# A change to a kernel

A Trainium2 kernel in raw Bass. Each change is traced through the code before it is run; then its result is given, and at the end why.

## The inputs

From the reference program:

~~~python
D_MODEL = 1024
BATCH = 1
SEQ = 512
DEPTH = 2
N_MIXERS = 3
POOL_WINDOWS = (2, 4, 8, 16)
POOL_GROUPS = len(POOL_WINDOWS)
POOL_GROUP_DIM = D_MODEL // POOL_GROUPS
SGU_CHUNK = 128
SGU_WIDTH = D_MODEL
SGU_HEAD_DIM = 128
SGU_HEADS = SGU_WIDTH // SGU_HEAD_DIM
MLA_HEADS = 16
MLA_Q_LORA = 256
MLA_KV_LORA = 128
MLA_NOPE = 128
MLA_ROPE = 64
MLA_V = 128
ROPE_THETA = 10000.0
Q_BLOCK = 128
D_FF = 4 * D_MODEL
RMS_EPS = 1e-6
LN_EPS = 1e-5
MAX_POS_OFFSET = 4096
N_POOL_LAYERS = len(range(0, DEPTH, N_MIXERS))
N_SGU_LAYERS = len(range(1, DEPTH, N_MIXERS))
N_MLA_LAYERS = len(range(2, DEPTH, N_MIXERS))
DEPTH_2 = 1
HEAD_DIM = 64
D_ATTN = D_MODEL // 2
D_RWKV = D_MODEL - D_ATTN
N_Q_HEADS = D_ATTN // HEAD_DIM
N_KV_HEADS = max(1, N_Q_HEADS // 4)
Q_PER_KV = N_Q_HEADS // N_KV_HEADS
D_KV = N_KV_HEADS * HEAD_DIM
WINDOW = 128
BLOCK = 128
N_BUCKETS = 32
MAX_DISTANCE = 128
N_RWKV_HEADS = D_RWKV // HEAD_DIM
LORA_DECAY = 64
LORA_ICLR = 64
LORA_GATE = 128
def setup_inputs(seed=0):
    out = dict(first_inputs(seed))
    for name, value in second_inputs(seed + 1).items():
        if name != "x":
            out[name + "_2"] = value
    return out
def setup_inputs(seed=0):
    import zlib
    import numpy as np
    out = dict(_drawn_inputs(seed))
    spreads = {}
    factors = {'sgu_ln_g': 2.818,
     'sgu_ln_b': 8.0,
     'norm_mix_post_2': 3.461,
     'norm_ffn_pre_2': 3.413,
     'norm_ffn_post_2': 4.987,
     'sinks_2': 8.0,
     'ln_x_g_2': 4.145,
     'ln_x_b_2': 4.465,
     'conv_b_2': 3.446}
    for name, (base, spread) in spreads.items():
        noise = np.random.default_rng([zlib.crc32(name.encode()), seed]).standard_normal(out[name].shape)
        drawn = base * np.exp(spread * noise) if base else spread * noise
        out[name] = __import__('jax').numpy.asarray(drawn.astype(out[name].dtype))
    for name, factor in factors.items():
        out[name] = (out[name] * factor).astype(out[name].dtype)
    return out
~~~

## The kernel

This version passes the check below. Parts that the changes do not touch are left out, as marked.

~~~python
import math
from contextlib import ExitStack
import numpy as np
import concourse.bass as bass
from concourse import mybir
F32 = mybir.dt.float32
FR = mybir.dt.float32r
ACT = mybir.ActivationFunctionType
ALU = mybir.AluOpType
AX = mybir.AxisListType.X
P = 128
D = 1024
DT = D // P
T = 512
DFF = 4096
POOL_WINDOWS = (2, 4, 8, 16)
RMS_EPS = 1e-6
# ... lines 18 to 26 left out
VEC_AT = {}
_at = 0
for _name, _rows in VECS:
    VEC_AT[_name] = _at
# ... lines 31 to 40 left out
def constants():
    r = np.arange(P)
    row, col = r[:, None], r[None, :]
# ... lines 44 to 70 left out
SLABS = {"mlp0": 0, "sgu_in": 32, "sgu_out": 40, "mlp1": 44, "proj": 76, "w_out": 86, "ffn": 90}
N_SLABS = 138
GROUPS = {"mlp0": 0, "sgu_in": 12, "sgu_out": 16, "mlp1": 18, "proj": 30, "w_out": 35, "ffn": 37}
PROJ_TILES = ((18, 19, 10, 11), (12, 13, 4, 5), (0, 1, 2, 3), (6, 7, 8, 9), (14, 15, 16, 17))
UNITS = 8
LOOKED_AHEAD = 1
def emptied_by():
# ... lines 78 to 84 stand in the diff
        table.append([])
        for e in tiles:
# ... lines 87 to 101 left out
WIDE = wide_uses()
WIDE_AT = {use: x for x, use in enumerate(WIDE)}
WIDE_EMPTIER = {"values": "act", "scores": "dve", "pair_b": "dve", "pair_k": "dve", "rows": "act", "probs": "act",
                "gate": "act", "bonus": "dve", "attn": "act"}
WIDE_EMPTIED = [(WIDE_EMPTIER[name], sum(WIDE_EMPTIER[n] == WIDE_EMPTIER[name] for n, _ in WIDE[:x + 1]))
                for x, (name, _) in enumerate(WIDE)]
ADA_RING = 4
# ... lines 109 to 119 stand in the diff
    "act": ("silu_made", "table_made", "bs_copied", "v_rooted", "second_rooted", "scale_copied", "first_copied", "decay_copied", "rates_copied", "keys_squared",
            "key_norms_rooted", "o_squared", "o_rooted"),
# ... lines 122 to 136 left out
class Tally:
    def __init__(self, sem):
        self.sem, self.n = sem, 0
    def on(self, ins):
        ins.then_inc(self.sem, 1)
        self.n += 1
        return self.n
class Places:
    def __init__(self, nc):
        def keep(name, shape, dt=F32):
            return nc.alloc_sbuf_tensor(name, shape, dt)
        self.xT = keep("xT", [P, DT, T])
# ... lines 149 to 152 left out
        self.gain = keep("gain", [P, 48])
        self.rstd_diag = keep("rstd_diag", [P, 4, P])
        self.rstd_rows = keep("rstd_rows", [P, 4])
        self.scale_rows = keep("scale_rows", [P, 2, 4])
        self.tmp = keep("tmp", [P, 2, T])
        self.sink = keep("sink", [P, 8])
        self.c_act = keep("c_act", [P, DT])
# ... lines 160 to 165 stand in the diff
            def place(name, shape, dt=F32):
                return stack.enter_context(nc.sbuf_tensor(name, shape, dt, side=side) if side
                                           else nc.sbuf_tensor(name, shape, dt))
            return stack, place
        def rings(n):
            stack, place = stage(self)
# ... lines 172 to 175 left out
        s, place = stage(self)
# ... lines 177 to 187 left out
        early, place = stage(self)
        self.h_hi = place("h_hi", [P, DT, T], FR)
        self.h_lo = place("h_lo", [P, DT, T], FR)
        s, place = stage(self)
# ... lines 192 to 197 left out
        s, place = stage(self)
# ... lines 199 to 210 left out
        s, place = stage(self)
# ... lines 212 to 215 left out
        s, place = stage(self)
        self.lora = place("lora", [P, T])
        self.scale = place("scale", [P, T])
        s.close()
        mixer, place = stage(self, "right")
        self.ar = place("ar", [P, 4, 2, T])
        self.kkT = place("kkT", [P, 4, T])
        self.vvT = place("vvT", [P, 4, T])
        self.bT = place("bT", [P, 4, T])
        self.gT = place("gT", [P, 4, T])
        self.bonus = place("bonus", [P, 4, T])
# ... lines 227 to 233 left out
        s, place_s = stage(self, "right")
# ... lines 235 to 239 left out
        self.bias = place_brief("bias", [P, 8, 256])
# ... lines 241 to 243 left out
        late, place = stage(self)
        self.attnT = place("attnT", [P, 4, T])
        self.o_rows = place("o_rows", [P, 4, 8, 64])
        s, place_s = stage(self)
# ... lines 248 to 270 left out
        m_parts, place = stage(self)
        self.m_hi = place("m_hi", [P, DT, T], FR)
        self.m_lo = place("m_lo", [P, DT, T], FR)
        s, place_s = stage(self)
        self.o_sq = place_s("o_sq", [P, 4, 8, 64])
        self.gs = place_s("gs", [P, 2, 4, 8])
# ... lines 277 to 283 stand in the diff
        late.close()
        mixer.close()
        ring = rings(2)
        s, place = stage(self)
        self.f_hi = place("f_hi", [P, DT, T], FR)
# ... lines 289 to 305 stand in the diff
        return hi[:, s % 2], lo[:, s % 2]
    def block(self, u):
# ... lines 308 to 311 left out
    def col(self, name, k):
        return self.vec[:, VEC_AT[name] + k:VEC_AT[name] + k + 1]
    def modv(self, layer, part, k):
        a = 54 * layer + 8 * part + k
        return self.mod[:, a:a + 1]
# ... lines 317 to 324 stand in the diff
    if norm in ADDED_ON_POOL:
        return "pool_added", 7 * ADDED_ON_POOL.index(norm) + k
    return "dve_added", sum(additions(n) for n in ADDED_ON_DVE[:ADDED_ON_DVE.index(norm)]) + k
def slab_sources(t):
    def block(w, k, cols):
        return w[512 * k:512 * k + 512, cols].rearrange("(k p) n -> p k n", p=P)
    def linear(w, kslabs, groups, k0=0):
# ... lines 332 to 336 left out
    def ffn():
        up, down = t["w_ffn_up_2"], t["w_ffn_down_2"]
        out = []
        for half in range(2):
# ... lines 341 to 377 left out
def sync_program(sy, t, out, m, sem):
    sy.dma_start(m.const[:, 0:P], t["const"][:, 0:P]).then_inc(sem("ident_in"), 16)
    sy.dma_start(m.vec_rows[:, :, :], t["vecs"].rearrange("(j p) n -> p j n", p=P)).then_inc(sem("vec_in"), 16)
# ... lines 381 to 390 left out
    for s, parts in enumerate(slab_sources(t)):
        if s == SLABS["w_out"]:
            blocks_in(sy, t, m, sem)
        if s >= 2:
            sy.wait_ge(sem("hi_made"), s - 1)
            sy.wait_ge(sem("lo_made"), s - 1)
        if len(parts) == 1:
            (cols, src), = parts
            for k in (0, 2):
                sy.dma_start(m.raw[:, s % 2, k:k + 2, cols], src[:, k:k + 2]).then_inc(sem(f"raw_in{s % 2}"), 16)
        else:
            for cols, src in parts:
                sy.dma_start(m.raw[:, s % 2, :, cols], src).then_inc(sem(f"raw_in{s % 2}"), 16)
        if s == SLABS["w_out"]:
# ... lines 405 to 415 stand in the diff
        engine, count = EMPTIED[group][n]
        te.wait_ge(sem(f"{engine}_emptied"), count)
    def slab(s, group, hi, lo, first, last, before_k=None, before_n=None, weights_stationary=True, k_outer=False, after_n=None):
# ... lines 419 to 421 left out
        order = [(n, k) for k in range(4) for n in range(4)] if k_outer else [(n, k) for n in range(4) for k in range(4)]
# ... lines 423 to 441 left out
    def norm_mean(norm, squares):
        name, count = added(norm, additions(norm))
        te.wait_ge(sem(name), count)
        apart = norm in LAST_APART
        for j in range(4):
            mm = te.matmul(bank[:, 4, j:j + 1], squares[:, 3, P * j:P * j + P], m.mean_ones[:, 0:1], start=j == 0, stop=not apart,
                           skip_group_check=True)
        if apart:
            te.wait_ge(sem("squared"), 8 * norm + 8)
# ... lines 451 to 463 stand in the diff
        te.matmul(m.rstd_bank, ones[:, :], m.rstd_diag[:, :, :].rearrange("p j t -> p (j t)"),
                  start=True, stop=True).then_inc(sem("spread"), 1)
    def normed(norm, k):
        te.wait_ge(sem("normed_hi"), 8 * NORMED[norm] + k + 1)
        te.wait_ge(sem("normed_lo"), 8 * NORMED[norm] + k + 1)
# ... lines 469 to 471 left out
        mm = te.transpose(bank[:, 7, P * j:P * j + P], m.vec_rows[:, j], ident)
# ... lines 473 to 524 left out
                te.wait_ge(sem("x_mixed"), 2 * g - 1 + n)
# ... lines 526 to 538 left out
    def mlp(layer, norm, next_norm, u_hi, u_lo, sq, beside=None):
        s0, g0 = SLABS[f"mlp{layer}"], GROUPS[f"mlp{layer}"]
        norm_spread(norm)
        for half in range(2):
            for g in range(4):
                group, s = g0 + 6 * half + g, s0 + 16 * half + 2 * g
                for k in range(2):
                    def before_n(n):
# ... lines 547 to 549 left out
                            te.wait_ge(sem("x_mixed"), 8)
                    def before_k(kk):
# ... lines 552 to 554 left out
            for g in range(2):
                group, s = g0 + 6 * half + 4 + g, s0 + 16 * half + 8 + 4 * g
                for k in range(4):
                    def before_n(n):
                        emptied(group - 1, n)
                    def before_k(kk):
# ... lines 561 to 585 left out
    def two_slabs(name, g, hi, lo, before_k=None, weights_stationary=True, k_outer=False, beside=None):
        group, s = GROUPS[name] + g, SLABS[name] + 2 * g
        for k in range(2):
            def before_n(n):
# ... lines 590 to 681 left out
    def blocks(part):
# ... lines 683 to 686 left out
        for j in (2 * part, 2 * part + 1):
            tok = slice(P * j, P * j + P)
# ... lines 689 to 695 left out
    for place in range(5):
        group, s = GROUPS["proj"] + place, SLABS["proj"] + 2 * place
        for k in range(2):
            def before_n(n):
                emptied(group - 1, n)
            def before_k(kk):
# ... lines 702 to 723 left out
        n, half = divmod(it, 2)
# ... lines 725 to 731 left out
        mm.then_inc(sem("wide_full"), 1)
# ... lines 733 to 738 left out
        mm.then_inc(sem("wide_full"), 1)
    def values(it):
        n, half = divmod(it, 2)
        te.wait_ge(sem("wide_emptied_act"), WIDE_EMPTIED[WIDE_AT["probs", it]][1])
# ... lines 743 to 754 left out
        mm.then_inc(sem("wide_full"), 1)
    def pair(name, u, stationary):
        j, i0, slot = m.block(u)
        tok = slice(P * j, P * j + P)
# ... lines 759 to 762 left out
        mm.then_inc(sem("wide_full"), 1)
    def rows(u):
        j, i0, slot = m.block(u)
        tok = slice(P * j, P * j + P)
        b = wide("rows", u)
        te.wait_ge(sem("kend_made"), u + 1)
# ... lines 769 to 773 left out
        mm.then_inc(sem("wide_full"), 1)
    def key_values(u):
        slot = m.block(u)[2]
        te.wait_ge(sem("wide_emptied_dve"), WIDE_EMPTIED[WIDE_AT["pair_k", u]][1])
        te.wait_ge(sem("wide_emptied_act"), WIDE_EMPTIED[WIDE_AT["rows", u]][1])
# ... lines 779 to 789 left out
            te.wait_ge(sem("pt_made"), u)
# ... lines 791 to 852 left out
        te.wait_ge(sem("pt_made"), u + 1)
        before = 2 * u if c else 2 * (u - 2) + 1
# ... lines 855 to 874 left out
        mm.then_inc(sem("wide_full"), 1)
# ... lines 876 to 880 left out
        mm.then_inc(sem("wide_full"), 1)
# ... lines 882 to 885 left out
        mm.then_inc(sem("wide_full"), 1)
# ... lines 887 to 896 left out
    for u in range(UNITS):
# ... lines 898 to 920 left out
        step(u, 0)
# ... lines 922 to 927 stand in the diff
            mm = te.transpose(bank[:, 4 + i, P * j:P * j + P], m.o_rows[:, j].rearrange("p h d -> p (h d)")[:, P * i:P * i + P], ident)
# ... lines 929 to 932 left out
    for g in range(2):
        group, s = GROUPS["w_out"] + g, SLABS["w_out"] + 2 * g
        for k in range(2):
            def before_n(n):
# ... lines 937 to 953 stand in the diff
            group, s = g0 + 10 * half + i, s0 + 24 * half + 2 * i
            for k in range(2):
# ... lines 956 to 962 stand in the diff
            group, s = g0 + 10 * half + 8 + g, s0 + 24 * half + 16 + 4 * g
            for k in range(4):
                def before_n(n):
                    emptied(group - 1, n)
                def before_k(kk):
# ... lines 968 to 983 stand in the diff
    def split_to(until):
        for s in range(made["slabs"], min(until + 1, N_SLABS)):
# ... lines 986 to 989 left out
            se.activation(m.ring(s)[0], m.raw[:, slot], ACT.Copy).then_inc(sem("hi_made"), 1)
            made["slabs"] = s + 1
    def emptied(group, n):
        engine, count = EMPTIED[group][n]
        se.wait_ge(sem(f"{engine}_emptied"), count)
    def full(last_slab, group, n):
        if n < 3:
            se.wait_ge(sem("tile_full"), 3 * group + n + 1)
# ... lines 998 to 1006 stand in the diff
        place = squares[:, (k - 1) % 3] if k else squares[:, 3]
        se.activation(place, src, ACT.Square).then_inc(sem("squared"), 1)
    def root(norm):
        se.wait_ge(sem("meaned"), norm + 1)
        se.activation(m.rstd_rows[:, :], bank[:, 4, 0:4], ACT.Sqrt, bias=m.eps[:, 0:1]).then_inc(sem("rooted"), 1)
    def normalise_hi(norm, hi, shift=None):
        for k in range(DT):
            se.wait_ge(sem("scaled"), 8 * NORMED[norm] + k + 1)
            if shift:
                ins = se.activation(hi[:, k], m.tmp[:, k % 2], ACT.Identity, bias=shift(k))
            else:
                ins = se.activation(hi[:, k], m.tmp[:, k % 2], ACT.Copy)
            ins.then_inc(sem("normed_hi"), 1)
# ... lines 1020 to 1042 left out
        se.activation(m.h[:, k, 16:], m.tmp[:, k % 2], ACT.Identity, bias=m.modv(0, 0, k)).then_inc(sem("h_made"), 1)
# ... lines 1044 to 1046 left out
    se.wait_ge(sem("x_mixed"), 8)
# ... lines 1048 to 1052 left out
        for half in range(2):
# ... lines 1054 to 1062 left out
                    se.activation(m.tmp[:, n % 2], bank[:, n], ACT.Relu).then_inc(sem("act_emptied"), 1)
# ... lines 1064 to 1092 left out
        place = m.tmp[:, (o - 1) % 2] if o else m.first_rstd
# ... lines 1094 to 1106 left out
        s, group = SLABS["sgu_in"] + 2 * g, GROUPS["sgu_in"] + g
# ... lines 1108 to 1120 left out
            se.activation(place, bank[:, n], ACT.Gelu).then_inc(sem("act_emptied"), 1)
# ... lines 1122 to 1176 left out
        s, group = SLABS["proj"] + 2 * place, GROUPS["proj"] + place
# ... lines 1178 to 1185 left out
                se.activation(dest[o], bank[:, n], ACT.Copy, scale=0.125 if o < 4 else 1.0).then_inc(sem("act_emptied"), 1)
# ... lines 1187 to 1202 left out
    se.wait_ge(sem("spread"), NORM_FINAL + 1)
# ... lines 1204 to 1222 left out
    def wide_full(name, u):
        x = WIDE_AT[name, u]
        se.wait_ge(sem("wide_full"), x + 1)
        return 2 * (x % 2)
    def exps(it, heads):
        n, half = divmod(it, 2)
# ... lines 1229 to 1231 left out
        for i in heads:
            ins = se.activation(m.scores[:, i, j0:], m.scores[:, i, j0:], ACT.Exp, bias=sm[:, 1, i:i + 1],
                                accum_out=sm[:, 3, i:i + 1])
# ... lines 1235 to 1241 left out
        se.activation(m.p_t[:, j0:].rearrange("p q i t -> p q (i t)"), bank[:, b + j0:b + 2], ACT.Copy).then_inc(sem("wide_emptied_act"), 1)
# ... lines 1243 to 1250 left out
                      flat[:, 768:1024].rearrange("p (i h d) -> p i h d", i=2, h=2), ACT.Copy).then_inc(sem("wide_emptied_act"), 1)
# ... lines 1252 to 1255 left out
    def out_copy(u):
# ... lines 1257 to 1259 left out
        to = m.o_rows[:, j, 2 * i0:2 * i0 + 4].rearrange("p (i h) d -> p h i d", h=2)
# ... lines 1261 to 1272 left out
    se.activation(m.v_rows[:, :, :], bank[:, b].rearrange("p (n d) -> p n d", n=4), ACT.Copy).then_inc(sem("wide_emptied_act"), 1)
# ... lines 1274 to 1276 left out
    for u in range(UNITS):
# ... lines 1278 to 1291 left out
        else:
            for part in range(2):
                b = wide_full("gate", part)
                se.activation(m.gT[:, 2 * part:2 * part + 2], bank[:, b:b + 2], ACT.Copy).then_inc(sem("wide_emptied_act"), 1)
        if u % 2:
            n = u // 2
# ... lines 1298 to 1333 stand in the diff
        for i in range(8):
            s, group = s0 + 2 * i, g0 + i
            split_to(s + 2)
            for n in range(4):
# ... lines 1338 to 1341 left out
                se.activation(m.conv[:, n], bank[:, n], ACT.Identity, scale=m.col("conv_w_2", 128 + place),
                              bias=m.col("conv_b_2", place)).then_inc(sem("conv_started"), 1)
            split_to(s + 3)
            for n in range(2):
                tile = 16 * half + 2 * i + n
                emptied(group, n)
                se.activation(m.conv[:, n], m.conv[:, n], ACT.Gelu_apprx_tanh).then_inc(sem("gate_made"), 1)
                se.wait_ge(sem("f_made"), tile + 1)
                se.activation(m.u3_hi[:, 2 * i + n], m.conv[:, n], ACT.Copy).then_inc(sem("f_hi_made"), 1)
        for g in range(2):
            s, group = s0 + 16 + 4 * g, g0 + 8 + g
            for k in range(4):
# ... lines 1354 to 1369 stand in the diff
def vector_program(ve, t, m, sem):
    bank, ident = m.bank, m.ident
    own = Tally(sem("dve_step"))
# ... lines 1373 to 1385 left out
    def emptied(group, n):
        engine, count = EMPTIED[group][n]
        ve.wait_ge(sem(f"{engine}_emptied"), count)
    def inverse_and_diagonal(norm):
        ve.wait_ge(sem("rooted"), norm + 1)
        n = own.on(ve.reciprocal(m.rstd_rows[:, :], m.rstd_rows[:, :]))
        ve.wait_ge(own.sem, n)
        ve.tensor_tensor(m.rstd_diag[:, :, :], ident.unsqueeze(1).broadcast_to([P, 4, P]),
                         m.rstd_rows[:, :].unsqueeze(2).broadcast_to([P, 4, P]), ALU.mult).then_inc(sem("diag_made"), 1)
    def add_square(norm, k, squares):
        before = 8 * norm + k + 1
        ve.wait_ge(sem("squared"), before)
        if k > 1:
            name, count = added(norm, k - 1)
            ve.wait_ge(sem(name), count)
        ve.tensor_tensor(squares[:, 3], squares[:, 3], squares[:, (k - 1) % 3], ALU.add).then_inc(sem("dve_added"), 1)
    def normalise_lo(norm, src, lo, hi, gain, shift=None):
        at = 8 * NORMED[norm]
        ve.wait_ge(sem("spread"), norm + 1)
        def scale(k):
            if k >= 2:
                ve.wait_ge(sem("normed_hi"), at + k - 1)
                ve.wait_ge(sem("normed_lo"), at + k - 1)
            ve.scalar_tensor_tensor(out=m.tmp[:, k % 2], in0=src[:, k], scalar=gain(k), in1=m.rstd_bank,
                                    op0=ALU.mult, op1=ALU.mult).then_inc(sem("scaled"), 1)
        scale(0)
        for k in range(DT):
            if k + 1 < DT:
                scale(k + 1)
            ve.wait_ge(sem("scaled"), at + k + 1)
            ve.wait_ge(sem("normed_hi"), at + k + 1)
            if shift:
                ins = ve.scalar_tensor_tensor(out=lo[:, k], in0=m.tmp[:, k % 2], scalar=shift(k), in1=hi[:, k].bitcast(F32),
                                              op0=ALU.add, op1=ALU.subtract)
            else:
                ins = ve.tensor_tensor(lo[:, k], m.tmp[:, k % 2], hi[:, k].bitcast(F32), ALU.subtract)
            ins.then_inc(sem("normed_lo"), 1)
# ... lines 1423 to 1447 left out
        return ve.scalar_tensor_tensor(out=m.gain[:, at:at + 8], in0=m.mod[:, scale_at:scale_at + 8], scalar=1.0,
                                       in1=m.vec[:, norm_at:norm_at + 8], op0=ALU.add, op1=ALU.mult)
# ... lines 1450 to 1462 left out
    ve.wait_ge(sem("spread"), 1)
    for k in range(DT):
        if k >= 2:
            ve.wait_ge(sem("h_made"), k - 1)
        ve.scalar_tensor_tensor(out=m.tmp[:, k % 2], in0=m.xT[:, k], scalar=m.gain[:, k:k + 1], in1=m.rstd_bank,
                                op0=ALU.mult, op1=ALU.mult).then_inc(sem("h_scaled"), 1)
# ... lines 1469 to 1476 left out
        ve.scalar_tensor_tensor(out=m.pooled[:, 2 * g:2 * g + 2], in0=source[:, :, 16:], scalar=1.0 / POOL_WINDOWS[g], in1=hg,
                                op0=ALU.mult, op1=ALU.subtract)
        inv_count = m.cst("pool_inv", 16 * g, 16).unsqueeze(1).broadcast_to([P, 2, 16])
        ve.wait_ge(sem("h_made"), 8)
# ... lines 1481 to 1488 left out
                                    op0=ALU.mult, op1=ALU.add).then_inc(sem("x_mixed"), 1)
# ... lines 1490 to 1520 left out
    def mlp(layer, norm, next_norm, gain, shift, u_hi, u_lo, sq, beside=None):
# ... lines 1522 to 1524 left out
        for half in range(2):
# ... lines 1526 to 1530 left out
                    ve.wait_ge(sem("act_emptied"), EMPTIED[g0 + 6 * half + g][n][1])
# ... lines 1532 to 1553 left out
                                            op0=ALU.mult, op1=ALU.add).then_inc(sem("dve_emptied"), 1)
# ... lines 1555 to 1564 left out
        ve.scalar_tensor_tensor(out=m.h_lo[:, o], in0=m.xT[:, o], scalar=m.gain[:, 40 + o:41 + o], in1=m.h_hi[:, o].bitcast(F32),
                                op0=ALU.mult, op1=ALU.subtract).then_inc(sem("gained_lo"), 1)
# ... lines 1567 to 1648 left out
        s, group = SLABS["sgu_out"] + 2 * g, GROUPS["sgu_out"] + g
# ... lines 1650 to 1658 left out
                                    op0=ALU.mult, op1=ALU.add).then_inc(sem("dve_emptied"), 1)
# ... lines 1660 to 1694 left out
                                        in1=dest[o][:, 1:], op0=ALU.mult, op1=ALU.add).then_inc(sem("dve_emptied"), 1)
# ... lines 1696 to 1718 left out
    def keys_decayed():
# ... lines 1720 to 1726 left out
        for i in range(4):
            ins = ve.tensor_tensor(kk4[:, i, :, 1:], kk4[:, i, :, 1:], cum4[:, i, :, 0:63], ALU.mult)
# ... lines 1729 to 1735 left out
    def r_decayed():
        for i in range(4):
            ve.wait_ge(sem("dve_emptied"), EMPTIED[GROUPS["proj"] + 3][i][1])
            ins = ve.tensor_tensor(m.rT[:, i], m.rT[:, i], m.cum[:, i], ALU.mult)
        ins.then_inc(sem("r_decayed"), 1)
    def inverses(high, low):
# ... lines 1742 to 1744 left out
        for r in range(high, low - 1, -1):
# ... lines 1746 to 1751 left out
            ins = ve.tensor_tensor(m.y[:, 0:r, r:32], m.y[:, 0:r, r:32], part, ALU.subtract)
# ... lines 1753 to 1759 left out
        ve.tensor_tensor(m.bT[:, n], bank[:, n], m.scale[:, :], ALU.mult).then_inc(sem("dve_emptied"), 1)
# ... lines 1761 to 1764 left out
        ve.scalar_tensor_tensor(out=dest[o][:, 1:], in0=m.bT[:, n, 0:T - 1], scalar=m.col("rwkv_shift_mix_2", o - 6),
                                in1=dest[o][:, 1:], op0=ALU.mult, op1=ALU.add).then_inc(sem("first_shifted"), 1)
# ... lines 1767 to 1827 left out
    def wide_full(name, u):
# ... lines 1829 to 1872 left out
    def unit_ends(u):
        j, i0, slot = m.block(u)
        tok = slice(P * j, P * j + P)
# ... lines 1876 to 1880 left out
        for c in range(2):
            b, at = ((4, 256), (5, 256))[c]
            ins = ve.tensor_tensor(m.pt[:, :, c], m.pdiag[:, :, c], bank[:, b, at:at + 128].rearrange("p (i k) -> p i k", i=2), ALU.add)
# ... lines 1884 to 1894 left out
    for u in range(UNITS):
# ... lines 1896 to 1912 left out
        if u + 2 == UNITS:
            ve.wait_ge(sem("blocks_in"), 128)
            for i in range(4):
                ins = ve.scalar_tensor_tensor(out=m.bonus[:, i], in0=m.rT[:, i], scalar=m.col("r_k_2", i), in1=m.kkT[:, i],
# ... lines 1917 to 1939 left out
    ve.wait_ge(sem("wide_emptied_act"), WIDE_EMPTIED[WIDE_AT["gate", 1]][1])
    n = own.on(ve.tensor_tensor(m.oT[:, :, :], m.oT[:, :, :], m.bonus[:, :, :], ALU.add))
    ve.wait_ge(own.sem, n)
    ve.tensor_tensor(m.oT[:, :, :], m.oT[:, :, :], m.gT[:, :, :], ALU.mult).then_inc(sem("o_gated"), 1)
    ve.wait_ge(sem("mix_hi"), 1)
    ve.tensor_tensor(m.m_lo[:, 0:4], m.attnT[:, :, :], m.m_hi[:, 0:4].bitcast(F32), ALU.subtract).then_inc(sem("mix_lo"), 1)
# ... lines 1946 to 1971 stand in the diff
        for i in range(8):
            s, group = s0 + 2 * i, g0 + i
# ... lines 1974 to 1983 left out
            for n in range(2):
# ... lines 1985 to 1987 left out
                ve.tensor_tensor(m.conv[:, n], m.conv[:, n], m.conv[:, 2 + n], ALU.mult).then_inc(sem("f_made"), 1)
                ve.wait_ge(sem("f_made"), tile + 1)
                ve.wait_ge(sem("f_hi_made"), tile + 1)
                ve.tensor_tensor(m.u3_lo[:, 2 * i + n], m.conv[:, n], m.u3_hi[:, 2 * i + n].bitcast(F32), ALU.subtract).then_inc(sem("f_lo_made"), 1)
        for g in range(2):
            s, group = s0 + 16 + 4 * g, g0 + 8 + g
# ... lines 1994 to 2017 stand in the diff
    ge.dma_start(m.sink[:, :], t["sinks_2"].broadcast_to([P, 8])).then_inc(sem("rel_in"), 16)
    ge.dma_start(m.pool_w[:, :, :, :].rearrange("p g k n -> p (g k) n"),
                 t["pool_w"][0].rearrange("g (k p) n -> p (g k) n", p=P)).then_inc(sem("pool_w_in"), 16)
    def add_square(norm, k, squares):
        ge.wait_ge(sem("squared"), 8 * norm + k + 1)
        if k > 1:
            name, count = added(norm, k - 1)
            ge.wait_ge(sem(name), count)
        ge.tensor_tensor(squares[:, 3], squares[:, 3], squares[:, (k - 1) % 3], ALU.add).then_inc(sem("pool_added"), 1)
# ... lines 2027 to 2079 left out
    def unit_scaled(u):
# ... lines 2081 to 2086 left out
        for q, src in enumerate((m.kkT, m.bT)):
            ins = ge.tensor_tensor(m.kend[:, q].rearrange("p i (c s) -> p i c s", c=2),
                                   src[:, i0:i0 + 2, P * j:P * j + P].rearrange("p i (c s) -> p i c s", c=2),
                                   pc.unsqueeze(3).broadcast_to([P, 2, 2, 64]), ALU.mult)
        ins.then_inc(sem("kend_made"), 1)
        if u:
            ge.wait_ge(sem("pt_made"), u)
        ge.tensor_tensor(m.pdiag[:, :, :, :], m.cst("ident64").unsqueeze(1).unsqueeze(1).broadcast_to([P, 2, 2, 64]),
                         pc.unsqueeze(3).broadcast_to([P, 2, 2, 64]), ALU.mult).then_inc(sem("pdiag_made"), 1)
    ge.wait_ge(sem("slab_used"), SLABS["w_out"])
# ... lines 2097 to 2102 stand in the diff
    scalar_program(nc.scalar, t, m, sem)
    vector_program(nc.vector, t, m, sem)
# ... lines 2105 to 2111 left out
def laid_out(inputs):
# ... lines 2113 to 2117 left out
    w_in, w_out = arrays["w_in_2"].copy(), arrays["w_out_2"].copy()
# ... lines 2119 to 2142 left out
~~~

## The check

Each version is built for the chip and then run in the instruction-level simulator with its race detector on. The run must end, and the outputs must be finite and agree with the reference within bounds. A version can fail by a data race, a semaphore race, a deadlock, NaN or inf, wrong values, a read of memory that it has not written, or a refusal by the build. The simulator fills memory that was never written with NaN and refuses most reads of bytes that still belong to an earlier tile.

## Change 1, to the kernel above

~~~diff
--- before.py
+++ after.py
@@ -78,7 +78,7 @@
     mlp = (["act"] * 4 + ["dve"] * 2) * 2
     groups = [[e] * 4 for e in mlp + ["act"] * 4 + ["dve"] * 2 + mlp]
     groups += [["act" if o < 6 else "dve" for o in tiles] for tiles in PROJ_TILES]
-    groups += [["act"] * 4] * 2 + [["dve"] * 4] * 20
+    groups += [["dve"] * 4] * 22
     count = {"act": 0, "dve": 0}
     table = []
     for tiles in groups:
@@ -109,11 +109,11 @@
 ADA_ON_DVE = (0, 2, 3, 5, 6, 7, 9, 10, 11)
 ADA_ON_PE = (1, 4, 8)
 ADA1_LOADS = 24
-NORM_MIX0, NORM_MLP0, NORM_MIX1, NORM_MLP1, NORM_FINAL, NORM_POST, NORM_FFN, NORM_LAST = range(8)
+NORM_MIX0, NORM_MLP0, NORM_MIX1, NORM_MLP1, NORM_FINAL = range(5)
 ADDED_ON_POOL = (NORM_MIX0,)
-ADDED_ON_DVE = (NORM_MLP0, NORM_MIX1, NORM_MLP1, NORM_FINAL, NORM_POST, NORM_LAST)
+ADDED_ON_DVE = (NORM_MLP0, NORM_MIX1, NORM_MLP1, NORM_FINAL)
 NORM_PROJ = "proj"
-NORMED = {NORM_MLP0: 0, NORM_MIX1: 1, NORM_MLP1: 2, NORM_PROJ: 3, NORM_FFN: 4}
+NORMED = {NORM_MLP0: 0, NORM_MIX1: 1, NORM_MLP1: 2, NORM_PROJ: 3}
 MILESTONES = {
     "pe": ("vec_turned", "looked_up", "ws_turned", "bs_spread", "ws_summed", "second_meaned", "scale_spread", "decay_full", "rates_full",
             "key_norms_full", "key_norms_turned"),
@@ -160,6 +160,7 @@
         self.mean_ones = keep("mean_ones", [P, P])
         self.ones = keep("ones", [P, P])
         self.eps = keep("eps", [P, 3])
+        self.row_ms = keep("row_ms", [P, 5, 4])
         self.bank = nc.alloc_psum_tensor("bank", [P, 8, 512], F32)
         def stage(to, side=None):
             stack = ExitStack()
@@ -277,7 +278,7 @@
         self.oT = place_s("oT", [P, 4, T])
         s.close()
         s, place_s = stage(self)
-        self.mixed = place_s("mixed", [P, DT, T])
+        self.mixed = place_s("mixed", [P, 4, D])
         s.close()
         m_parts.close()
         ring.close()
@@ -289,17 +290,17 @@
         self.f_lo = place("f_lo", [P, DT, T], FR)
         self.u3_hi = place("u3_hi", [P, 16, T], FR)
         self.u3_lo = place("u3_lo", [P, 16, T], FR)
-        self.f = place("f", [P, DT, T])
+        self.f = place("f", [P, 4, D])
         self.conv = place("conv", [P, 4, T])
-        s.close()
-        s, place = stage(self)
-        self.sq_f = place("sq_f", [P, DT, T])
-        self.rows_out = place("rows_out", [P, 4, D])
+        self.last_g = place("last_g", [P, D])
         s.close()
         self.ident = self.cst("ident")
         self.rstd_bank = self.bank[:, 5]
         self.rT = self.ar[:, :, 1]
         self.kk = self.ar[:, :, 0]
+        self.x_before = self.ar[:, :, :, :].rearrange("p i a t -> p i (a t)")
+        self.x_rows2 = self.xT[:, :, :].rearrange("p (n k) t -> p n (k t)", n=4)
+        self.post_g, self.pre_g = (self.bT[:, 2 * q:2 * q + 2].rearrange("p i t -> p (i t)") for q in range(2))
         self.first_rstd = self.rstd_diag[:, :, :].rearrange("p j t -> p (j t)")
     def ring(self, s):
         hi, lo = self.rings[0 if s < SLABS["w_out"] else 1 if s < SLABS["ffn"] else 2]
@@ -317,8 +318,7 @@
     def ada_slot(self, g):
         n = g % ADA_RING
         return self.ada_ring[:, n] if n < ADA_RING - 1 else self.x_rows[:, :, :].rearrange("p j (a n) -> p (j a) n", a=2)
-LAST_APART = (NORM_MIX1, NORM_MLP1, NORM_POST, NORM_LAST)
-SUMMED_ON_PE = (NORM_FFN,)
+LAST_APART = (NORM_MIX1, NORM_MLP1)
 def additions(norm):
     return 6 if norm in LAST_APART else 7
 def added(norm, k):
@@ -405,11 +405,10 @@
             bias_in(sy, t, m, sem)
         elif s == SLABS["w_out"] + 1:
             inverses_in(sy, t, m, sem)
-    for half in range(2):
-        cols = slice(512 * half, 512 * half + 512)
-        sy.wait_ge(sem("rows_turned_out"), 4 * half + 4)
-        sy.dma_start(out[0].rearrange("(j p) n -> p j n", p=P)[:, :, cols], m.rows_out[:, :, cols]).then_inc(sem("stored"), 16)
-    sy.wait_ge(sem("stored"), 32)
+    for n in range(4):
+        sy.wait_ge(sem("x_finished"), n + 1)
+        sy.dma_start(out[0, P * n:P * n + P], m.f[:, n]).then_inc(sem("stored"), 16)
+    sy.wait_ge(sem("stored"), 64)
 def tensor_program(te, t, m, sem):
     bank, ident, ones = m.bank, m.ident, m.ones
     def emptied(group, n):
@@ -451,13 +450,6 @@
             for j in range(4):
                 mm = te.matmul(bank[:, 4, j:j + 1], squares[:, 0, P * j:P * j + P], m.mean_ones[:, 0:1], start=False, stop=True,
                                skip_group_check=True)
-        mm.then_inc(sem("meaned"), 1)
-    def norm_mean_of_all(norm, squares):
-        for k in range(DT):
-            te.wait_ge(sem("squared"), 8 * norm + k + 1)
-            for j in range(4):
-                mm = te.matmul(bank[:, 4, j:j + 1], squares[:, k, P * j:P * j + P], m.mean_ones[:, 0:1], start=k == 0 and j == 0,
-                               stop=k == DT - 1, skip_group_check=True)
         mm.then_inc(sem("meaned"), 1)
     def norm_spread(norm):
         te.wait_ge(sem("diag_made"), norm + 1)
@@ -922,6 +914,18 @@
         if u % 2:
             attn_back(u // 2)
     step(UNITS - 1, 1)
+    def x_to_rows(j):
+        if j >= 2:
+            te.wait_ge(sem("x_rowed"), j - 1)
+        else:
+            te.wait_ge(sem("wide_emptied_act"), WIDE_EMPTIED[WIDE_AT["attn", 3]][1])
+            te.wait_ge(sem("wide_emptied_dve"), WIDE_EMPTIED[WIDE_AT["bonus", 1]][1])
+        te.wait_ge(sem("x_final"), DT)
+        for k in range(DT):
+            mm = te.transpose(bank[:, 2 * (j % 2) + k // 4, P * (k % 4):P * (k % 4) + P], m.xT[:, k, P * j:P * j + P], ident)
+        mm.then_inc(sem("x_to_rows"), 1)
+    for j in range(4):
+        x_to_rows(j)
     te.wait_ge(sem("o_scaled"), MILESTONE["o_scaled"])
     for i in range(4):
         for j in range(4):
@@ -937,17 +941,19 @@
                 if g:
                     emptied(group - 1, n)
                 else:
-                    te.wait_ge(sem("wide_emptied_act"), WIDE_EMPTIED[WIDE_AT["attn", 3]][1])
-                    te.wait_ge(sem("wide_emptied_dve"), WIDE_EMPTIED[WIDE_AT["bonus", 1]][1])
+                    te.wait_ge(sem("x_rowed"), 3 + n // 2)
             def before_k(kk):
                 mix_ready(4 * k + kk)
             slab(s + k, group, m.m_hi[:, 4 * k:4 * k + 4], m.m_lo[:, 4 * k:4 * k + 4], k == 0, k == 1,
-                 before_k if g == 0 else None, before_n, k_outer=g == 0 and k == 0)
-    squares = m.ar[:, :, :, :].rearrange("p i a t -> p (i a) t")
-    norm_mean(NORM_POST, squares)
-    norm_spread(NORM_POST)
-    norm_mean_of_all(NORM_FFN, squares)
-    norm_spread(NORM_FFN)
+                 before_k if g == 0 else None, before_n, weights_stationary=False, k_outer=g == 0 and k == 0)
+    for n in range(4):
+        te.wait_ge(sem("h_made"), n + 1)
+        if n >= 2:
+            te.wait_ge(sem("f_in_lo"), n - 1)
+        b = 4 + 2 * (n % 2)
+        for k in range(DT):
+            mm = te.transpose(bank[:, b + k // 4, P * (k % 4):P * (k % 4) + P], m.mixed[:, n, P * k:P * k + P], ident)
+        mm.then_inc(sem("h_turned"), 1)
     s0, g0 = SLABS["ffn"], GROUPS["ffn"]
     for half in range(2):
         for i in range(8):
@@ -956,7 +962,9 @@
                 def before_n(n):
                     emptied(group - 1, n)
                 def before_k(kk):
-                    normed(NORM_FFN, 4 * k + kk)
+                    if k == 0 and kk == 0:
+                        te.wait_ge(sem("f_in_hi"), 4)
+                        te.wait_ge(sem("f_in_lo"), 4)
                 slab(s + k, group, m.f_hi[:, 4 * k:4 * k + 4], m.f_lo[:, 4 * k:4 * k + 4], k == 0, k == 1,
                      before_k if half == 0 and i == 0 else None, before_n)
         for g in range(2):
@@ -968,16 +976,7 @@
                     te.wait_ge(sem("f_hi_made"), 16 * half + 4 * k + kk + 1)
                     te.wait_ge(sem("f_lo_made"), 16 * half + 4 * k + kk + 1)
                 slab(s + k, group, m.u3_hi[:, 4 * k:4 * k + 4], m.u3_lo[:, 4 * k:4 * k + 4], k == 0, k == 3,
-                     before_k if g == 0 else None, before_n, k_outer=g == 0 and k == 0)
-    norm_mean(NORM_LAST, m.conv)
-    norm_spread(NORM_LAST)
-    for k in range(DT):
-        te.wait_ge(sem("x_finished"), k + 1)
-        if k >= 2:
-            te.wait_ge(sem("rows_turned_out"), k - 1)
-        for j in range(4):
-            mm = te.transpose(bank[:, 6 + k % 2, P * j:P * j + P], m.xT[:, k, P * j:P * j + P], ident)
-        mm.then_inc(sem("x_turned_back"), 1)
+                     before_k if g == 0 else None, before_n, weights_stationary=False, k_outer=g == 0 and k == 0)
 def scalar_program(se, t, m, sem):
     bank = m.bank
     made = {"slabs": 0}
@@ -998,9 +997,6 @@
         else:
             se.wait_ge(sem("slab_used"), last_slab + 1)
     def square(norm, k, src, squares):
-        if norm in SUMMED_ON_PE:
-            se.activation(squares[:, k], src, ACT.Square).then_inc(sem("squared"), 1)
-            return
         if k >= 4:
             name, count = added(norm, k - 3)
             se.wait_ge(sem(name), count)
@@ -1298,36 +1294,59 @@
             b = wide_full("attn", n)
             se.activation(m.attnT[:, :, P * n:P * n + P], bank[:, b].rearrange("p (i t) -> p i t", i=4), ACT.Copy).then_inc(sem("wide_emptied_act"), 1)
     out_copy(UNITS - 1)
+    def x_rowed(j):
+        if j == 0:
+            se.wait_ge(sem("pt_made"), UNITS)
+        se.wait_ge(sem("x_to_rows"), j + 1)
+        b = 2 * (j % 2)
+        se.activation(m.x_before[:, j], bank[:, b:b + 2].rearrange("p b t -> p (b t)"), ACT.Copy).then_inc(sem("x_rowed"), 1)
+    x_rowed(0)
+    x_rowed(1)
     se.wait_ge(sem("o_centred"), MILESTONE["o_centred"])
     o32, q32 = (a[:, :, :, :].rearrange("p j h d -> p (j h) d") for a in (m.o_rows, m.o_sq))
     se.activation(q32, o32, ACT.Square).then_inc(sem("o_squared"), 1)
+    x_rowed(2)
+    x_rowed(3)
     var = m.gs[:, 1].rearrange("p j h -> p (j h)")
     se.wait_ge(sem("o_varied"), MILESTONE["o_varied"])
     se.activation(var, var, ACT.Sqrt, scale=1.0 / 64, bias=m.eps[:, 2:3]).then_inc(sem("o_rooted"), 1)
     se.activation(m.m_hi[:, 0:4], m.attnT[:, :, :], ACT.Copy).then_inc(sem("mix_hi"), 1)
     se.wait_ge(sem("o_gated"), MILESTONE["o_gated"])
     se.activation(m.m_hi[:, 4:8], m.oT[:, :, :], ACT.Copy).then_inc(sem("mix_hi"), 1)
-    squares = m.ar[:, :, :, :].rearrange("p i a t -> p (i a) t")
     se.wait_ge(sem("mix_lo"), 2)
+    def post_rooted(n):
+        se.wait_ge(sem("post_squared"), 5 + n)
+        if n == 0:
+            se.wait_ge(sem("post_half"), 1)
+        se.activation(m.row_ms[:, 1, n:n + 1], m.row_ms[:, 1, n:n + 1], ACT.Sqrt, scale=1.0 / D,
+                      bias=m.row_ms[:, 0, n:n + 1]).then_inc(sem("post_rooted"), 1)
+    def ffn_rooted(n):
+        se.wait_ge(sem("x_mixed2"), n + 1)
+        se.activation(m.kkT[:, 0:2].rearrange("p i t -> p (i t)"), m.x_rows2[:, n], ACT.Square, accum_out=m.row_ms[:, 2, n:n + 1]).then_inc(sem("ffn_squared"), 1)
+        se.wait_ge(sem("ffn_squared"), n + 1)
+        se.activation(m.row_ms[:, 2, n:n + 1], m.row_ms[:, 2, n:n + 1], ACT.Sqrt, scale=1.0 / D, bias=m.eps[:, 0:1]).then_inc(sem("ffn_rooted"), 1)
+    def f_in_hi(n):
+        se.wait_ge(sem("h_turned"), n + 1)
+        b = 4 + 2 * (n % 2)
+        se.activation(m.f_hi[:, :, P * n:P * n + P], bank[:, b:b + 2].rearrange("p b (k t) -> p (b k) t", t=P), ACT.Copy).then_inc(sem("f_in_hi"), 1)
     for g in range(2):
         s, group = SLABS["w_out"] + 2 * g, GROUPS["w_out"] + g
         for k in range(2):
             split_to(s + k + 1)
-            if g and k == 0:
-                for o in range(4):
-                    emptied(group - 1, o)
-                    square(NORM_POST, o, m.mixed[:, o], squares)
         for n in range(4):
             full(s + 1, group, n)
+            se.activation(m.kkT[:, n], bank[:, n], ACT.Square, accum_out=m.row_ms[:, g, n:n + 1]).then_inc(sem("post_squared"), 1)
             if g:
-                square(NORM_POST, 4 + n, bank[:, n], squares)
-            se.activation(m.mixed[:, 4 * g + n], bank[:, n], ACT.Copy).then_inc(sem("act_emptied"), 1)
-    root(NORM_POST)
-    for k in range(DT):
-        se.wait_ge(sem("x_mixed2"), k + 1)
-        square(NORM_FFN, k, m.xT[:, k], squares)
-    root(NORM_FFN)
-    normalise_hi(NORM_FFN, m.f_hi)
+                post_rooted(n)
+                if n:
+                    ffn_rooted(n - 1)
+    f_in_hi(0)
+    ffn_rooted(3)
+    for n in range(1, 4):
+        f_in_hi(n)
+    def last_squared(g, n):
+        emptied(GROUPS["ffn"] + 18 + g, n)
+        se.activation(m.conv[:, n], m.f[:, n, 512 * g:512 * g + 512], ACT.Square, accum_out=m.row_ms[:, 3 + g, n:n + 1]).then_inc(sem("last_squared"), 1)
     for half in range(2):
         s0, g0 = SLABS["ffn"] + 24 * half, GROUPS["ffn"] + 10 * half
         split_to(s0 + 1)
@@ -1354,16 +1373,15 @@
                 split_to(s + k + 1)
                 if half and g and k == 0:
                     se.wait_ge(sem("f_lo_made"), 32)
-                    for o in range(4):
-                        emptied(group - 1, o)
-                        square(NORM_LAST, o, m.f[:, o], m.conv)
-    for o in range(4, 8):
-        emptied(GROUPS["ffn"] + 19, o - 4)
-        square(NORM_LAST, o, m.f[:, o], m.conv)
-    root(NORM_LAST)
-    for k in range(DT):
-        se.wait_ge(sem("x_turned_back"), k + 1)
-        se.activation(m.rows_out[:, :, P * k:P * k + P], bank[:, 6 + k % 2].rearrange("p (j f) -> p j f", j=4), ACT.Copy).then_inc(sem("rows_turned_out"), 1)
+                    for n in range(4):
+                        last_squared(0, n)
+    for n in range(4):
+        last_squared(1, n)
+        se.wait_ge(sem("last_squared"), 5 + n)
+        if n == 0:
+            se.wait_ge(sem("last_half"), 1)
+        se.activation(m.row_ms[:, 4, n:n + 1], m.row_ms[:, 4, n:n + 1], ACT.Sqrt, scale=1.0 / D,
+                      bias=m.row_ms[:, 3, n:n + 1]).then_inc(sem("last_rooted"), 1)
 def proj_dest(m):
     return ([m.qT[:, i] for i in range(4)] + [m.kT[:, :], m.vT[:, :]] + [m.rT[:, i] for i in range(4)] +
             [m.kkT[:, i] for i in range(4)] + [m.vvT[:, i] for i in range(4)] + [m.zT[:, i] for i in range(2)])
@@ -1946,26 +1964,59 @@
     ve.wait_ge(sem("o_gated"), MILESTONE["o_gated"])
     ve.wait_ge(sem("mix_hi"), 2)
     ve.tensor_tensor(m.m_lo[:, 4:8], m.oT[:, :, :], m.m_hi[:, 4:8].bitcast(F32), ALU.subtract).then_inc(sem("mix_lo"), 1)
-    squares = m.ar[:, :, :, :].rearrange("p i a t -> p (i a) t")
+    cols = [slice(512 * g, 512 * g + 512) for g in range(2)]
+    def post_gained(g, n):
+        ve.wait_ge(sem("post_squared"), 4 * g + n + 1)
+        if g == 0 and n == 0:
+            ve.wait_ge(sem("gains_in"), 32)
+        ve.tensor_tensor(m.mixed[:, n, cols[g]], bank[:, n], m.post_g[:, cols[g]], ALU.mult).then_inc(sem("dve_emptied"), 1)
+    def x_mixed(n):
+        ve.wait_ge(sem("post_rooted"), n + 1)
+        a = own.on(ve.reciprocal(m.row_ms[:, 1, n:n + 1], m.row_ms[:, 1, n:n + 1]))
+        ve.wait_ge(own.sem, a)
+        emptied(GROUPS["w_out"] + 1, n)
+        ve.wait_ge(sem("x_rowed"), 4)
+        ve.scalar_tensor_tensor(out=m.x_rows2[:, n], in0=m.mixed[:, n], scalar=m.row_ms[:, 1, n:n + 1], in1=m.x_before[:, n],
+                                op0=ALU.mult, op1=ALU.add).then_inc(sem("x_mixed2"), 1)
+    def h_made(n):
+        ve.wait_ge(sem("ffn_rooted"), n + 1)
+        a = own.on(ve.reciprocal(m.row_ms[:, 2, n:n + 1], m.row_ms[:, 2, n:n + 1]))
+        ve.wait_ge(own.sem, a)
+        ve.wait_ge(sem("x_mixed2"), n + 1)
+        ve.scalar_tensor_tensor(out=m.mixed[:, n], in0=m.x_rows2[:, n], scalar=m.row_ms[:, 2, n:n + 1], in1=m.pre_g,
+                                op0=ALU.mult, op1=ALU.mult).then_inc(sem("h_made"), 1)
+    def f_in_lo(n):
+        ve.wait_ge(sem("f_in_hi"), n + 1)
+        b, tok = 4 + 2 * (n % 2), slice(P * n, P * n + P)
+        ve.tensor_tensor(m.f_lo[:, :, tok], bank[:, b:b + 2].rearrange("p b (k t) -> p (b k) t", t=P),
+                         m.f_hi[:, :, tok].bitcast(F32), ALU.subtract).then_inc(sem("f_in_lo"), 1)
     for g in range(2):
         s = SLABS["w_out"] + 2 * g
         for k in range(2):
             split_to(s + k + 1)
             if g and k == 0:
-                for o in range(1, 4):
-                    add_square(NORM_POST, o, squares)
-    for o in range(4, 7):
-        add_square(NORM_POST, o, squares)
-    inverse_and_diagonal(NORM_POST)
-    ve.wait_ge(sem("spread"), NORM_POST + 1)
-    for k in range(DT):
-        n = own.on(ve.scalar_tensor_tensor(out=m.mixed[:, k], in0=m.mixed[:, k], scalar=m.col("norm_mix_post_2", k), in1=m.rstd_bank,
-                                           op0=ALU.mult, op1=ALU.mult))
-        ve.wait_ge(own.sem, n)
-        ve.wait_ge(sem("x_final"), k + 1)
-        ve.tensor_tensor(m.xT[:, k], m.xT[:, k], m.mixed[:, k], ALU.add).then_inc(sem("x_mixed2"), 1)
-    inverse_and_diagonal(NORM_FFN)
-    normalise_lo(NORM_FFN, m.xT, m.f_lo, m.f_hi, lambda k: m.col("norm_ffn_pre_2", k))
+                ve.wait_ge(sem("post_squared"), 4)
+                ve.tensor_scalar(m.row_ms[:, 0], m.row_ms[:, 0], 1.0 / D, RMS_EPS, ALU.mult, ALU.add).then_inc(sem("post_half"), 1)
+        for n in range(4):
+            post_gained(g, n)
+            if g:
+                x_mixed(n)
+                if n:
+                    h_made(n - 1)
+    f_in_lo(0)
+    h_made(3)
+    for n in range(1, 4):
+        f_in_lo(n)
+    def last_gained(g, n):
+        ve.wait_ge(sem("last_squared"), 4 * g + n + 1)
+        ve.tensor_tensor(m.f[:, n, cols[g]], m.f[:, n, cols[g]], m.last_g[:, cols[g]], ALU.mult).then_inc(sem("last_gained"), 1)
+    def finished(n):
+        ve.wait_ge(sem("last_rooted"), n + 1)
+        a = own.on(ve.reciprocal(m.row_ms[:, 4, n:n + 1], m.row_ms[:, 4, n:n + 1]))
+        ve.wait_ge(own.sem, a)
+        ve.wait_ge(sem("last_gained"), 5 + n)
+        ve.scalar_tensor_tensor(out=m.f[:, n], in0=m.f[:, n], scalar=m.row_ms[:, 4, n:n + 1], in1=m.x_rows2[:, n],
+                                op0=ALU.mult, op1=ALU.add).then_inc(sem("x_finished"), 1)
     for half in range(2):
         s0, g0 = SLABS["ffn"] + 24 * half, GROUPS["ffn"] + 10 * half
         split_to(s0 + 1)
@@ -1994,24 +2045,22 @@
             for k in range(4):
                 split_to(s + k + 1)
                 if half and g and k == 0:
-                    for o in range(1, 4):
-                        add_square(NORM_LAST, o, m.conv)
+                    ve.wait_ge(sem("last_squared"), 4)
+                    ve.tensor_scalar(m.row_ms[:, 3], m.row_ms[:, 3], 1.0 / D, RMS_EPS, ALU.mult, ALU.add).then_inc(sem("last_half"), 1)
+                    ve.wait_ge(sem("last_g_in"), 16)
+                    for n in range(4):
+                        last_gained(0, n)
             for n in range(4):
-                o = 4 * g + n
                 full(s + 3, group, n)
                 if half == 0:
-                    ve.tensor_copy(m.f[:, o], bank[:, n]).then_inc(sem("dve_emptied"), 1)
+                    ve.tensor_copy(m.f[:, n, cols[g]], bank[:, n]).then_inc(sem("dve_emptied"), 1)
                 else:
-                    ve.tensor_tensor(m.f[:, o], m.f[:, o], bank[:, n], ALU.add).then_inc(sem("dve_emptied"), 1)
-                    if g and n:
-                        add_square(NORM_LAST, o - 1, m.conv)
-    inverse_and_diagonal(NORM_LAST)
-    ve.wait_ge(sem("spread"), NORM_LAST + 1)
-    for k in range(DT):
-        n = own.on(ve.scalar_tensor_tensor(out=m.f[:, k], in0=m.f[:, k], scalar=m.col("norm_ffn_post_2", k), in1=m.rstd_bank,
-                                           op0=ALU.mult, op1=ALU.mult))
-        ve.wait_ge(own.sem, n)
-        ve.tensor_tensor(m.xT[:, k], m.xT[:, k], m.f[:, k], ALU.add).then_inc(sem("x_finished"), 1)
+                    ve.tensor_tensor(m.f[:, n, cols[g]], m.f[:, n, cols[g]], bank[:, n], ALU.add).then_inc(sem("dve_emptied"), 1)
+                    if g:
+                        if n:
+                            finished(n - 1)
+                        last_gained(1, n)
+    finished(3)
 def gpsimd_program(ge, t, m, sem):
     ge.dma_start(m.rel[0:32, :], t["rel_bias_2"]).then_inc(sem("rel_in"), 16)
     ge.dma_start(m.pooled[0:33, 6, 0:384], t["buckets"]).then_inc(sem("rel_in"), 16)
@@ -2097,6 +2146,15 @@
     unit_scaled(0)
     for u in range(1, UNITS):
         unit_scaled(u)
+    def gain(to, name):
+        a = VEC_AT[name]
+        return ge.dma_start(to, t["vecs"][a:a + 8].rearrange("r n -> (r n)").unsqueeze(0).broadcast_to([P, D]))
+    ge.wait_ge(sem("kend_made"), UNITS)
+    ge.wait_ge(sem("wide_full"), WIDE_AT["pair_b", UNITS - 1] + 1)
+    gain(m.post_g, "norm_mix_post_2").then_inc(sem("gains_in"), 16)
+    gain(m.pre_g, "norm_ffn_pre_2").then_inc(sem("gains_in"), 16)
+    ge.wait_ge(sem("f_in_lo"), 4)
+    gain(m.last_g[:, :], "norm_ffn_post_2").then_inc(sem("last_g_in"), 16)
 def program(nc, t, out):
     m, sem = Places(nc), Sems(nc)
     tensor_program(nc.tensor, t, m, sem)
~~~

### Trace

1. Hunks in order.
 - Emptier table: both w_out groups move from "act" to "dve".
 - Norm constants: NORM_POST, NORM_FFN and NORM_LAST go, with their LAST_APART, SUMMED_ON_PE and NORMED entries.
 - Places: adds row_ms [P,5,4]; mixed and f become [P,4,D]; last_g [P,D] is added; sq_f and rows_out go; x_before is a view of ar, x_rows2 of xT, post_g and pre_g of bT.
 - sync: four row stores of m.f[:, n] on x_finished.
 - PE: x_to_rows into banks 0-3; w_out and ffn down with weights_stationary=False; transposes of mixed into banks 4-7 between waits on h_made and f_in_lo.
 - ACT: x_rowed, post_squared, post_rooted, ffn_rooted, f_in_hi, last_squared, last_rooted.
 - DVE: post_gained, x_mixed, h_made, f_in_lo, last_gained, finished.
 - Pool: three broadcast gain loads.

2. x_to_rows. Transpose k of block j writes bank 2*(j%2)+k//4, columns 128*(k%4), so j=0 fills banks 0,1 and j=1 fills banks 2,3. j=2 waits x_rowed >= 1 and j=3 waits x_rowed >= 2. ACT reads bank[:, b:b+2], 1024 columns, into x_before[:, j], also 1024. Could ACT overwrite ar while it is still read? PE's earlier reads precede x_to_rows in PE order, and matmuls complete in order; x_rowed(0) also waits pt_made 8. w_out g=0 waits x_rowed 3+n//2: 3 for banks 0,1 (last used by j=2), 4 for banks 2,3. That agrees. Where DVE empties bonus 1 relative to o_centred is left out.

3. w_out emptying. ACT squares bank n with accum into row_ms[:, g, n]; DVE's post_gained waits post_squared 4*g+n+1 and multiplies the same bank by post_g, then increments dve_emptied. So the two engines' reads of one bank are ordered. One PSUM input per Vector instruction is legal. The table's 22 dve groups match: 2 for w_out, 20 for ffn.

4. Post norm statistics. post_half scales row 0 to sum/D + eps after post_squared 4. post_rooted(n) waits post_squared 5+n and, at n=0, post_half, then takes sqrt(row1/D + row0). DVE's reciprocal waits post_rooted n+1 and its own step before the scalar is used. x_mixed(n) writes x_rows2[:, n] over xT after x_rowed 4, which follows PE's reads of xT. ACT's scratch kkT: each rewrite follows a wait on its own earlier squares (post_squared 5+n, ffn_squared n+1). Closed.

5. Loop order at g=1. ACT n=0: post_rooted(0). n=1: post_rooted(1), then ffn_rooted(0) waiting x_mixed2 1. DVE n=0: x_mixed(0). n=1: x_mixed(1), then h_made(0) waiting ffn_rooted 1. Last: ACT f_in_hi(0), then ffn_rooted(3); DVE f_in_lo(0), then h_made(3). No cycle appears.

6. The mixed transposes. PE does:
 `te.wait_ge(sem("h_made"), n + 1)`, then eight transposes reading `m.mixed[:, n, P * k:P * k + P]`.
 The intended producer is DVE's `.then_inc(sem("h_made"), 1)` on the write of m.mixed[:, n]. Is that name fresh? It is not. ACT, in the first layer, has `se.activation(m.h[:, k, 16:], m.tmp[:, k % 2], ACT.Identity, bias=m.modv(0, 0, k)).then_inc(sem("h_made"), 1)`, and the DVE pool code has `ve.wait_ge(sem("h_made"), 8)`. So the count already stands at 8 from layer 0, k=0..7. No printed line clears it.

7. Values by hand. PE reaches n=0 with h_made = 8: 8 >= 1 passes at once. n=1: 8 >= 2 passes. n=2 needs f_in_lo >= 1, and 8 >= 3 passes. n=3: 8 >= 4 passes. DVE's own increments make 9 to 12, which no wait asks for. Nothing in PE's wait list therefore names DVE's write of mixed for n=0.

8. Does another edge order it? PE's preceding work is the last w_out group, whose before_n waits only on emptied(group - 1, n), meaning post_gained(0, n). After the matmul into bank 0 of g=1, DVE still has to run post_gained(1,0), writing mixed[:, 0, 512:1024], then x_mixed(0), then h_made(0), rewriting mixed[:, 0]. These need ACT's post_squared and post_rooted and, for h_made(0), ffn_rooted. PE does not wait for any of them. Its transposes k=4..7 of n=0 read columns that post_gained(1,0) writes, and all eight read what h_made(0) overwrites. Both are unordered accesses to SBUF. n=1 is the same. For n=2, f_in_lo >= 1 comes after h_made(2) in DVE program order, though a wait on f_in_lo is not needed to see the fault. The gap is long: PE runs straight on while DVE must still do several dependent instructions.

9. What it would hold: mixed[:, 0, 0:512] carries the gained but unscaled w_out product; the upper half may hold older bytes of the region. Values would be wrong as well, but the unordered read comes first. Does the shared name make a semaphore race? PE's wait for 1 is met by ACT's old increments alone, all eight of which were already awaited by DVE long before DVE's four are issued, so the increments themselves are ordered; the unordered pair is the data.

10. Other places, briefly. f_in_hi and f_in_lo alternate banks 4,5 and 6,7, with f_in_lo waiting f_in_hi, and PE's reuse at n=2 waiting f_in_lo 1: ordered. FFN's before_k waits f_in_hi 4 and f_in_lo 4. last_squared(0, n) waits group ffn+18, and its writes to conv follow f_lo_made 32. last_gained totals 4, then 5+n in finished: agrees. Stores wait x_finished n+1, and stored reaches 4*16 = 64.

11. Pool gains. Writes to bT follow kend_made 8 and wide_full of pair_b 7; DVE waits gains_in 32, the full count of both DMAs. last_g waits f_in_lo 4, after the mixer buffers' last printed reads, and DVE waits last_g_in 16. The flattened vecs rows give index 128*r+n, the same order as col(). The stage grows by 4 KiB for last_g; the total cannot be formed from the printed lines.

12. Weighing. The design is otherwise carefully ordered, but the reused semaphore name leaves PE's reads of m.mixed for n=0 and n=1 with no order against DVE's writes, on every schedule. Wrong values would follow behind it, and a semaphore complaint is the less likely label. The forecast is a data race on mixed, PE against DVE.

Verdict before the run: it fails with a data race (chance of passing: 4 in 100).

### Result

The version failed with a data race.

~~~text
RaceCondition: Single-core race (core 0)
READ(mixed) without proper synchronization with prior op WRITE(mixed) which is DVE instruction #1010, but this READ is only synchronized with DVE instructions through #1007.
Prior Instruction I-13050 : DVE TensorTensor wait:S[post_squared]>=5 out=[dt.float32@mixed_set+512:[[4096, 128], [1, 512]]] in=[dt.float32@bank_set:[[4096, 128], [1, 512]], dt.float32@bT_set+512:[[2048, 128], [1, 512]]] op=AluOpType.mult  update:S[dve_emptied]++1
Current Instruction I-6508 :  PE Matmult out=[dt.float32@bank_set+2560:[[4096, 128], [1, 128]]] in=[dt.float32@const_set:[[1536, 128], [1, 128]], dt.float32@mixed_set+512:[[4096, 128], [1, 128]]] start_tensor_calc=True stop_tensor_calc=True is_transpose=True tile_size=(128, 128) tile_position=(0, 0) 
~~~

## Trying a fix

Steps 6 to 8 found this fault. DVE #1010 is post_gained(1,0), with post_squared >= 5, writing mixed+512. PE's transpose k=4 of n=0 reads mixed+512 while ordered only through #1007. A repair must give the new producer its own count; the same spent count serves n=1.

~~~diff
--- before.py
+++ after.py
@@ -948,5 +948,5 @@
                  before_k if g == 0 else None, before_n, weights_stationary=False, k_outer=g == 0 and k == 0)
     for n in range(4):
-        te.wait_ge(sem("h_made"), n + 1)
+        te.wait_ge(sem("h_rows_made"), n + 1)
         if n >= 2:
             te.wait_ge(sem("f_in_lo"), n - 1)
@@ -1985,5 +1985,5 @@
         ve.wait_ge(sem("x_mixed2"), n + 1)
         ve.scalar_tensor_tensor(out=m.mixed[:, n], in0=m.x_rows2[:, n], scalar=m.row_ms[:, 2, n:n + 1], in1=m.pre_g,
-                                op0=ALU.mult, op1=ALU.mult).then_inc(sem("h_made"), 1)
+                                op0=ALU.mult, op1=ALU.mult).then_inc(sem("h_rows_made"), 1)
     def f_in_lo(n):
         ve.wait_ge(sem("f_in_hi"), n + 1)
~~~

The new name starts at zero and only h_made(n) raises it, so PE's wait for n + 1 orders every transpose of mixed[:, n] after its last write. No cycle appears: h_made(3) needs f_in_lo(0), which needs only h_turned 1. One more semaphore is taken from a pool whose use is not fully printed. A race that the first one hid, such as an overlap of f_hi with mixed in left-out placements, remains the main risk; a pass is likelier. Chance of passing: 77 in 100.

The patched version passed the check.

The run confirms that a separate count closes the race, and no second fault appeared; the patched version was not run on a chip. This is a cure: PE now waits for each normalised row. It gives up no part of the change, and the only order added is the intended one. The two hunks belong together and were not tested apart. The try's sentence that a repair must give the producer its own count is too strict: keeping the name and waiting for `n + 9` at PE would be another mend, not run, if no left-out line raises `h_made`.

## Why change 1 failed

A wait for at least a count does not order the waiter after a new producer when other increments have already reached that count; the rule follows from the code and the message. Before the change, no printed PE line read `m.mixed`: its first FFN slabs took their operands behind `normed(NORM_FFN, 4 * k + kk)`.

A chip could be harmed: the Trainium skill's architecture page says engines synchronise only through semaphores, so PE could transpose unfinished rows. Not run.

The trace in hindsight. Steps 6 to 8 decided it: the count of 8, and the missing edge to the second-half write, whose columns step 8 names as k=4 to 7.

Step 4 is false where "each rewrite follows a wait on its own earlier squares". At g=1, n=0 ACT rewrites `m.kkT[:, 0]` after only `full(s + 1, group, n)`; `post_squared` 5 is awaited later, in `post_rooted(0)`. The order there runs through PE's `emptied(group - 1, n)` and DVE's `post_squared` wait, so the conclusion holds.

Step 6's k=0..7 leans on a left-out loop header; the printed wait for 8 supports it. Step 9's doubt is settled: a data race was reported. Its wrong values were not observed.

To carry over. When a change adds a counting semaphore to a kernel whose counts are never reset, search the whole program for the same name: a wait for n + 1 does not order the reader after the new producer if earlier increments alone can reach that count.
